# A change to a kernel

A Trainium2 kernel in Tile. Each change is traced through the code before it is run; then its result is given, and at the end why.

## The inputs

From the reference program:

~~~python
D_MODEL = 1024
BATCH = 1
SEQ = 256
DEPTH = 2
DEC_BATCH = 8
DEC_SEQ = 4
PAST_LEN = 2048
PAGE_SIZE = 128
HEAD_DIM = 128
DN_HEADS = 4
DN_DK = HEAD_DIM
DN_DV = HEAD_DIM
DN_QKV = 2 * DN_HEADS * DN_DK + DN_HEADS * DN_DV
CONV_W = 4
RET_HEADS = 4
RET_DK = HEAD_DIM
RET_DV = HEAD_DIM
RET_WIDTH = RET_HEADS * RET_DV
ROPE_BASE = 10000.0
ML_HEADS = 4
ML_DK = HEAD_DIM
ML_DV = HEAD_DIM
ML_WIDTH = ML_HEADS * ML_DV
D_FF = 4 * D_MODEL
CHUNK = 64
DEEPNORM_ALPHA = (2 * DEPTH) ** 0.25
DEEPNORM_BETA = (8 * DEPTH) ** -0.25
LN_EPS = 1e-5
RMS_EPS = 1e-6
PROJ_SIZES = (DN_QKV, DN_HEADS * DN_DV, DN_HEADS, DN_HEADS,
              RET_HEADS * RET_DK, RET_HEADS * RET_DK, RET_WIDTH, RET_WIDTH,
              ML_HEADS * ML_DK, ML_HEADS * ML_DK, ML_WIDTH, ML_WIDTH, ML_HEADS, ML_HEADS,
              3 * D_MODEL)
PROJ_WIDTH = sum(PROJ_SIZES)
kernel_name = 'hybrid_deltanet_retention_mlstm_step'
~~~

The reference program's inputs, by name, type and shape:

~~~text
x_prompt: float32 [1, 256, 1024]
x_sample: float32 [8, 4, 1024]
state_dn_conv: float32 [2, 8, 3, 1536]
state_dn_S: float32 [2, 8, 4, 128, 128]
state_ret_R: float32 [2, 8, 4, 128, 128]
state_ml_C: float32 [2, 8, 4, 128, 128]
state_ml_n: float32 [2, 8, 4, 128]
state_ml_m: float32 [2, 8, 4]
w_in: float32 [2, 1024, 9232]
dn_conv_w: float32 [2, 4, 1536]
dn_A_log: float32 [2, 4]
dn_dt_bias: float32 [2, 4]
dn_norm_w: float32 [2, 128]
ml_i_bias: float32 [2, 4]
ml_f_bias: float32 [2, 4]
ml_norm_w: float32 [2, 512]
w_br_a: float32 [2, 512, 1024]
w_br_b: float32 [2, 512, 1024]
w_br_c: float32 [2, 512, 1024]
w_out: float32 [2, 1024, 1024]
ln1_g: float32 [2, 1024]
ln1_b: float32 [2, 1024]
w_ff1: float32 [2, 1024, 4096]
w_ff2: float32 [2, 4096, 1024]
ln2_g: float32 [2, 1024]
ln2_b: float32 [2, 1024]
~~~

## The kernel

This version passes the check below. Parts that the changes do not touch are left out, as marked.

~~~python
from contextlib import nullcontext
import numpy as np
import concourse.bass as bass
import concourse.tile as tile
from concourse import mybir
from concourse._compat import with_exitstack
F32 = mybir.dt.float32
F32R = mybir.dt.float32r
BF16 = mybir.dt.bfloat16
I32 = mybir.dt.int32
AF = mybir.ActivationFunctionType
ALU = mybir.AluOpType
AX = mybir.AxisListType
PSUM = bass.MemoryType.PSUM
DRAM = bass.MemoryType.DRAM
AHEAD_IN = (0, 0, 0, 0, 1, 2, 3, 4, 5)
AHEAD_FF = (0, 0, 0, 0, 0, 0, 0, 0, 5)
GROUP = 3
FILL_C = (3, 3, 2, 3)
FILL_T = (12, 8, 8)
FILL_M = (4, 4, 4)
FILL_Q = (72, 8, 8, 2)
FILL_X = (8, 11, 10, 9, 8, 8, 10, 10, 9)
P = 128
D = 1024
T = 288
TP = 256
NB = 8
NS = 4
H = 4
L = 2
DFF = 4096
ALPHA = (2 * L) ** 0.25
LN_EPS = 1e-5
RMS_EPS = 1e-6
PAST = 2048
BIG = 1e30
SEG = {}
# ... lines 39 to 44 left out
CVW = 315
SB0 = 259
CONST = {}
_W = 0
# ... lines 49 to 54 left out
CONST_W = _W
def host_consts():
    c = np.zeros((P, CONST_W), np.float32)
    def put(n, a):
        o, s = CONST[n]
        c[:, o:o + s] = a
    half = 64
    e = np.linspace(0.0, 1.0, half, dtype=np.float32)
    inv = (np.float32(1.0) / np.power(10000.0, e.astype(np.float64)).astype(np.float32)).astype(np.float32)
    pos = np.concatenate([np.arange(TP), np.tile(PAST + np.arange(NS), NB)]).astype(np.float32)
# ... lines 65 to 79 left out
    hh, tok = np.arange(P) // 32, np.arange(P) % 32
    bb, tt = tok // NS, tok % NS
    same = (hh[:, None] == hh[None, :]) & (bb[:, None] == bb[None, :])
# ... lines 83 to 137 left out
    eye16 = np.tile(np.eye(16, dtype=np.float32).reshape(1, 256), (72, 1))
    return c, m.reshape(P, -1), sel, lgam, np.eye(P, dtype=np.float32), eye16
CHUNKS = ("dq", "dk", "dv", "z", "rq", "rk", "rv", "rg", "mq", "mk", "mv", "mo", "g")
# ... lines 141 to 145 left out
VECS = {}
_V = 0
# ... lines 148 to 151 left out
VEC_W = _V
def tiles_of(w, kt, cw):
    l, k, n = w.shape
    w = w.reshape(l, k // (kt * P), kt, P, n // cw, cw)
    return np.ascontiguousarray(w.transpose(0, 1, 4, 3, 2, 5)).reshape(l, k // (kt * P), n // cw, P, kt * cw)
# ... lines 157 to 175 left out
        st = i[n].reshape(L, 4, 8, P, P).transpose(0, 1, 3, 2, 4)
# ... lines 177 to 180 left out
    def put(n, a):
        o, s = VECS[n]
        v[:, :, o:o + s] = a
# ... lines 184 to 200 left out
OUTS = (("y", (P, 8 * T)), ("o_conv", (L, P, 12 * 27)), ("p_S", (L, P, 512)), ("p_R", (L, P, 512)),
# ... lines 202 to 209 left out
    ps = [asc(r[k].reshape(L, P, H, P).transpose(0, 2, 1, 3)).reshape(L, 1, H, P, P) for k in ("p_S", "p_R", "p_C")]
# ... lines 211 to 218 left out
def tile_trunk(ctx, tc, a):
    nc = tc.nc
    GAM4 = host_consts()[3]
    V, S, G, PE, SP = nc.vector, nc.scalar, nc.gpsimd, nc.tensor, nc.sync
    def pool(name, bufs, **k):
        return ctx.enter_context(tc.tile_pool(name=name, bufs=bufs, **k))
    cp = pool("cp", 1)
    wp = pool("wp", 4)
    xp = pool("xp", 1)
    bp = pool("bp", 16)
# ... lines 229 to 235 left out
    def nm(s):
        cnt[0] += 1
        return f"{s}_{cnt[0]}"
    def B(name, dt=F32):
        return bp.tile([P, 1260], dt, tag="B", name=nm(name))
    def u9(tl):
        return tl[:, :1152].rearrange("p (u s) -> p u s", s=P)
    def h4(tl):
        return tl[:, :1152].rearrange("p (h t) -> p h t", t=T)
    def HT(name, dt=F32):
        return hp.tile([P, 512], dt, tag="H", name=nm(name))
    def R(name, dt=F32):
        return rp.tile([P, T], dt, tag="R", name=nm(name))
    def PX(name):
        return pmx.tile([P, 512], F32, tag="px", name=nm(name))
    def PM(name):
        return pmm.tile([P, 512], F32, tag="pm", name=nm(name))
    def K(name, *shape, dt=F32, bufs=None):
        kw = {} if bufs is None else {"bufs": bufs}
        return kp.tile([P] + list(shape), dt, tag=name, name=nm(name), **kw)
    XF = xp.tile([P, 8, T], F32, tag="XF", name=nm("XF"))
    XH = xp.tile([P, 8, T + 2], F32R, tag="XH", name=nm("XH"))
    XL = xp.tile([P, 8, T + 2], F32R, tag="XL", name=nm("XL"))
    ones = cp.tile([P, P], F32, name="ones")
    V.memset(ones, 1.0 / 128.0)
    QM = [cp.tile([P, H, T], F32, name=f"QM{i}") for i in range(2)]
    for m_ in QM:
        G.memset(m_, 0.0)
    RB = cp.tile([P, T], F32R, name="RB")
    V.memset(RB.bitcast(F32), 0.0)
    vec = cp.tile([P, L, VEC_W], F32, name="vec")
    ident = cp.tile([P, P], F32, name="ident")
    cst = cp.tile([P, CONST_W], F32, name="cst")
    msk = cp.tile([P, 7, P], BF16, name="msk")
    selr = cp.tile([P, 8], F32, name="selr")
    sel = cp.tile([P, 8], F32R, name="sel")
    def C(n):
        o, s_ = CONST[n]
        return cst[:, o:o + s_]
    def VEC(l, n_, i, n=1):
        o = VECS[n_][0] + i
        return vec[:, l, o:o + n]
    def split(dst_h, dst_l, src, scale=None):
        if scale is None:
            S.copy(dst_h, src)
            V.tensor_tensor(dst_l, src, dst_h.bitcast(F32), op=ALU.subtract)
        else:
            S.activation(dst_h, src, AF.Copy, scale=scale)
            V.scalar_tensor_tensor(dst_l, src, scale, dst_h.bitcast(F32), op0=ALU.mult, op1=ALU.subtract)
    class Stream:
        def __init__(self, blocks, KT):
            self.blocks, self.KT, self.after = list(blocks), KT, None
            self.ready = []
        def get(self, where="W", parts=1):
            if not self.ready:
                KT = self.KT
                sw = 1024 // KT
                r = wp.tile([P, KT, sw], F32, tag="wr", name=nm("wr"))
# ... lines 294 to 297 left out
                if where == "W":
                    hi = wp.tile([P, KT, sw], F32R, tag="wh", name=nm("wh"), bufs=3)
                    lo = wp.tile([P, KT, sw], F32R, tag="wl", name=nm("wl"), bufs=3)
# ... lines 301 to 308 left out
    def mm3(ps, hi, lo, xh, xl, start=True, stop=True):
        KT = len(xh)
        for k in range(KT):
            PE.matmul(ps, hi[:, k, :], xh[k], start=start and k == 0, stop=False)
            PE.matmul(ps, hi[:, k, :], xl[k], start=False, stop=False)
            PE.matmul(ps, lo[:, k, :], xh[k], start=False, stop=stop and k == KT - 1)
    def mm3_group(pss, tiles, xh, xl, ks=range(8)):
        for k in ks:
            for ps, (hi, lo) in zip(pss, tiles):
                PE.matmul(ps, hi[:, k, :], xh[k], start=k == 0, stop=False)
                PE.matmul(ps, hi[:, k, :], xl[k], start=False, stop=False)
                PE.matmul(ps, lo[:, k, :], xh[k], start=False, stop=k == 7)
# ... lines 321 to 323 left out
        V.tensor_scalar(y.bitcast(I32), x.bitcast(I32), 1, None, op0=ALU.logical_shift_right)
        V.tensor_scalar(y.bitcast(I32), y.bitcast(I32), -1, 0x5F1FFFF9, op0=ALU.mult, op1=ALU.add)
        V.tensor_tensor(t_, y, y, op=ALU.mult)
        V.tensor_tensor(t_, t_, x, op=ALU.mult)
        V.tensor_scalar(t_, t_, -0.703952253, 0.703952253 * 2.38924456, op0=ALU.mult, op1=ALU.add)
        V.tensor_tensor(y, y, t_, op=ALU.mult)
        V.tensor_tensor(t_, y, y, op=ALU.mult)
        V.tensor_tensor(t_, t_, x, op=ALU.mult)
        u_ = f("rsu")
        V.tensor_scalar(u_, t_, 0.375, -1.25, op0=ALU.mult, op1=ALU.add)
        V.tensor_tensor(u_, u_, t_, op=ALU.mult)
        V.scalar_tensor_tensor(out, u_, 1.875, y, op0=ALU.add, op1=ALU.mult)
    def bc(col, n):
        return col.unsqueeze(2).to_broadcast([col.shape[0], col.shape[1], n])
    def bcm(m, n):
        return m.unsqueeze(1).to_broadcast([P, n, m.shape[1]])
    GRP = ((0, 4), (4, 8), (8, 9))
    def transpose9(src_p, src_s, evac):
        for g, (u0, u1) in enumerate(GRP):
            ps = PX("tp")
            for u in range(u0, u1):
                src = src_p(u // 4, u % 4) if u < 8 else src_s
                PE.transpose(ps[:, (u - u0) * P:(u - u0 + 1) * P], src, ident)
            evac(u0, u1, ps[:, :(u1 - u0) * P].rearrange("p (u s) -> p u s", s=P))
    ps = PX("warm")
# ... lines 349 to 356 left out
            tiles0 = [first_st.get("B", 2)]
    def in_stream(l, seg, n):
        return Stream([a["w_in"][l, CH0[seg] + i] for i in range(n)], 8)
    def gate_weights(l):
        gw = R("gw")[:, :TP].rearrange("p (k c) -> p k c", k=8)
        SP.dma_start(gw.rearrange("p k c -> p (k c)"), a["w_gate"][l])
        return gw
    def prefetch_in(l):
        sk, sv = in_stream(l, "dk", 4), in_stream(l, "dv", 4)
        got, gw = [], []
        def at(f):
            if f == 2:
                gw.append(gate_weights(l))
            n = AHEAD_IN[f]
            while len(got) < n:
                got.append((sk if len(got) < 4 else sv).get("B"))
            return got[:GROUP], (got[GROUP:], sv, gw[0] if gw else None)
        return at
    tiles0 += [first_st.get("B", 2), first_st.get("B", 2)]
# ... lines 376 to 378 left out
        ps = PM("pj")
# ... lines 380 to 382 left out
    for l in range(L):
        xh = [XH[:, k, :T] for k in range(8)]
        xl = [XL[:, k, :T] for k in range(8)]
        later = []
        def tick(n=1):
            while later and n:
                later.pop(0)()
                n -= 1
        def proj(seg, fn, st=None, done=(), n=4):
            st = in_stream(l, seg, n) if st is None else st
            for j in range(n):
                if j < len(done):
                    fn(j, done[j])
                    continue
                hi, lo = st.get()
                ps = PM("pj")
                mm3(ps[:, :T], hi, lo, xh, xl)
                fn(j, ps[:, :T])
                tick()
        class Filler:
            def __init__(self, seg, ev):
                self.st, self.ev, self.j, self.k = in_stream(l, seg, 4), ev, 0, 0
                self.done = self.then = None
# ... lines 406 to 428 left out
        def paced(fill, ms, f):
            if not ms:
                return f()
            with tc.issue_after(pe_last[0].ins):
                ins = fill(0, ms)
            with tc.issue_after(ins.ins) if ins is not None else nullcontext():
                return f()
        pe_last = [None]
        tiles, st_dv, gw = first[1]
        tiles = tiles + [st_dv.get()]
# ... lines 439 to 448 left out
        def silu_gate(seg, fill=False):
            ZG = h4(B("ZG"))
            def ev(j, ps):
                S.activation(ZG[:, j, :], ps, AF.Tanh, scale=0.5)
                V.scalar_tensor_tensor(ZG[:, j, :], ZG[:, j, :], 1.0, ps, op0=ALU.add, op1=ALU.mult)
            if fill:
                return ZG, Filler(seg, ev)
            proj(seg, ev)
            return ZG
        def tproj(seg, scale=None, fill=False):
            X_ = h4(B(seg))
            def ev(j, ps):
                if scale is None:
                    S.copy(X_[:, j, :], ps)
                else:
                    S.activation(X_[:, j, :], ps, AF.Copy, scale=scale)
            if fill:
                return X_, Filler(seg, ev)
            proj(seg, ev)
            return X_
        def sample_of(X_, name):
            s_ = K(name, H, 32, bufs=1)
            V.tensor_copy(s_, X_[:, :, TP:T])
            return s_.rearrange("p h t -> p (h t)")
        def rotary(X_):
            Y_ = h4(B("rot"))
            SP.dma_start(Y_[0:64], X_[64:128])
            SP.dma_start(Y_[64:128], X_[0:64])
            V.tensor_tensor(X_, X_, bcm(C("cos"), 4), op=ALU.mult)
            V.tensor_tensor(Y_, Y_, bcm(C("sin"), 4), op=ALU.mult)
            V.tensor_tensor(X_, X_, Y_, op=ALU.add)
            return X_
# ... lines 481 to 483 left out
        def conv_group(gi, seg, st=None, done=()):
            CV = B("CV")
# ... lines 486 to 490 left out
            def ev(j, ps):
                S.copy(cv[:, j, 3:SB0], ps[:, :TP])
                S.copy(cvs[:, j, :, 3:7], ps[:, TP:T].rearrange("p (b t) -> p b t", t=NS))
# ... lines 494 to 498 left out
            CO = B("CO")
# ... lines 500 to 502 left out
            for j in range(4):
                S.activation(co[:, j, :n], cv[:, j, 0:n], AF.Copy, scale=VEC(l, "conv", gi * 4 + j))
                for w in range(1, 4):
                    V.scalar_tensor_tensor(co[:, j, :n], cv[:, j, w:w + n], VEC(l, "conv", 12 * w + gi * 4 + j),
# ... lines 507 to 513 left out
        GT = R("GT")
        ps = PX("gate")
        for k in range(8):
            q = 32 * (k % 4)
            PE.matmul(ps[q:q + 32, :T], gw[:, k, :], XF[:, k, :], start=k < 4, stop=k >= 4, tile_position=(0, q))
        gp = R("gp")
        S.copy(gp, ps[:, :T])
        ps = PX("gate")
        for q in range(4):
            PE.matmul(ps[32 * q:32 * q + 32, :T], C("gsel")[:, 4 * q:4 * q + 32], gp, start=True, stop=True,
                      tile_position=(0, 32 * q))
        S.activation(GT, ps[:, :T], AF.Identity, bias=VEC(l, "gb", 0))
        conv_group(1, "dk", None, dn_[:4])
        conv_group(2, "dv", st_dv, dn_[4:])
        conv_group(0, "dq")
        if l == 0:
            SP.dma_start(cst[:, c0:], a["c_f32"][:, c0:])
        sc = K("sc", 1)
        V.memset(sc, -1.0)
# ... lines 533 to 539 left out
        U = R("U")
        V.tensor_scalar(U, GT, C("sgn"), None, op0=ALU.mult)
        E_ = R("E")
        S.activation(E_, U, AF.Abs)
        S.activation(E_, E_, AF.Exp, scale=-1.0)
        den = R("den")
        V.tensor_scalar(den, E_, 2.0, None, op0=ALU.add)
        V.reciprocal(den, den)
        V.tensor_tensor(E_, E_, den, op=ALU.mult)
        s2 = den
        V.tensor_tensor(s2, E_, E_, op=ALU.mult)
# ... lines 551 to 554 left out
        V.scalar_tensor_tensor(pl, pl, 1.0, E_, op0=ALU.add, op1=ALU.mult)
        V.tensor_scalar(U, U, 0.0, None, op0=ALU.max)
        V.scalar_tensor_tensor(U, pl, 2.0, U, op0=ALU.mult, op1=ALU.add)
        V.tensor_scalar(U, U, sc, None, op0=ALU.mult)
        CS = R("CS")
        V.tensor_tensor_scan(CS, C("rm"), U, 0.0, op0=ALU.mult, op1=ALU.add)
        Fr, gc = CS[32:36], CS[64:68]
        IT = R("IT")
# ... lines 563 to 567 left out
        V.tensor_scalar(ax_[:, 0:1], ax_[:, 0:1], 0.0, None, op0=ALU.max)
        V.tensor_tensor(ax_[:, TP::NS], ax_[:, TP::NS], VEC(l, "mrow", 0, NB)[32:36], op=ALU.max)
        Mt = R("M")
        Mr = Mt[32:36]
# ... lines 572 to 574 left out
        LB = R("LB")
        def s84(ap):
            return ap[:, TP:T].rearrange("p (b t) -> p b t", t=NS)
        g_p = gc[:, :TP].rearrange("p (c t) -> p c t", t=P)
        V.tensor_copy(LB[64:68, :TP].rearrange("p (c t) -> p c t", t=P), g_p[:, :, P - 1:P].to_broadcast([4, 2, P]))
        V.tensor_copy(s84(LB[64:68]), s84(gc)[:, :, 3:4].to_broadcast([4, NB, NS]))
        V.tensor_copy(LB[32:36, :TP], Mr[:, TP - 1:TP].to_broadcast([4, TP]))
        V.tensor_copy(s84(LB[32:36]), s84(Mr)[:, :, 3:4].to_broadcast([4, NB, NS]))
        V.tensor_tensor(RS2[32:36], LB[64:68], gc, op=ALU.subtract)
# ... lines 584 to 586 left out
        mo_ = K("mo", 9)
        V.tensor_tensor(mo_[32:36, 0:1], Fr[:, TP - 1:TP], Mr[:, TP - 1:TP], op=ALU.add)
        V.tensor_tensor(mo_[32:36, 1:9], Fr[:, TP + 3::NS], Mr[:, TP + 3::NS], op=ALU.add)
        rc_ = R("rc")
        V.tensor_copy(rc_[0:4], gc)
# ... lines 592 to 602 left out
        V.memset(dv_, 0.0)
        S.activation(dv_[64:68], gc[:, TP + 3::NS], AF.Exp)
        V.tensor_tensor(dv_[32:36], VEC(l, "mrow", 0, NB)[32:36], Mr[:, TP + 3::NS], op=ALU.subtract)
        S.activation(dv_[32:36], dv_[32:36], AF.Exp)
        for i in range(2):
            V.tensor_tensor(dr[:, i], C("dsel").rearrange("p (i b h) -> p i b h", i=2, b=NB)[:, i],
                            dv_.unsqueeze(2).to_broadcast([P, NB, H]), op=ALU.mult)
        fill(FILL_C[0])
        ps = PX("dec")
        PE.matmul(ps[:, :64], ones, dr.rearrange("p i b h -> p (i b h)"), start=True, stop=True)
        fill(FILL_C[1])
        DEC = K("DEC", 2, 32)
        V.tensor_scalar(DEC.rearrange("p i x -> p (i x)"), ps[:, :64], 128.0, None, op0=ALU.mult)
        COL = K("COL", 8, 9)
        ps = PX("colp")
# ... lines 618 to 625 left out
        ps = PX("cols")
        for i, RS in enumerate((RS1, RS2)):
            rep = K("rep", 4, 32)
            V.tensor_copy(rep, RS[:, TP:T].unsqueeze(1).to_broadcast([P, 4, 32]))
            PE.transpose(ps[:, i * P:(i + 1) * P], rep.rearrange("p r t -> p (r t)"), ident)
        fill(FILL_C[3])
# ... lines 632 to 635 left out
        V.tensor_copy(rep.rearrange("p q (r s) -> p q r s", s=8),
                      RS2[:, TP:T].rearrange("p (q s) -> p q s", s=8).unsqueeze(2).to_broadcast([P, 4, 4, 8]))
        PE.transpose(ps[:, 2 * P:3 * P], rep.rearrange("p r t -> p (r t)"), ident)
        WX = K("WX", 2, H)
        S.activation(WX, ps[:, 2 * P:3 * P].rearrange("p (y x) -> p y x", x=32)[:, 1:3, 0:H], AF.Exp)
        EC = K("EC", 6, 9)
# ... lines 642 to 645 left out
        ngc, hb, be = cd[:, 0, :], cd[:, 1, :], cd[:, 2, :]
        V.tensor_scalar(ngc, gcol, -1.0, None, op0=ALU.mult)
        V.tensor_scalar(hb, beta, 0.5, None, op0=ALU.mult)
        V.tensor_tensor(be, beta, egc, op=ALU.mult)
# ... lines 650 to 652 left out
        KP, KS = u9(B("KP")), u9(B("KS"))
        def ev_k(u0, u1, ps):
            S.activation(KS[:, u0:u1], ps, AF.Square)
            if u0 < 8:
                V.tensor_tensor(KP[:, u0:u1], ps, bc(egl[:, u0:u1], P), op=ALU.mult)
# ... lines 658 to 666 left out
        V.tensor_tensor(be, be, br2, op=ALU.mult)
        V.tensor_tensor(br2, br2, beta, op=ALU.mult)
        def kt(u):
            return cs_ if u == 8 else co[:, u % 4, (u // 4) * P:(u // 4 + 1) * P]
# ... lines 671 to 677 left out
        QS = u9(B("QS"))
# ... lines 679 to 684 left out
        def mm4(name, lhs, rhs, u0=0, u1=4):
            ps = PX(name)
            for u in range(u0, u1):
                pe_last[0] = PE.matmul(ps[:, (u - u0) * P:(u - u0 + 1) * P], lhs(u), rhs(u), start=True, stop=True)
            return ps[:, :(u1 - u0) * P].rearrange("p (u s) -> p u s", s=P)
        def row_blocks():
            r_ = h4(B("RBD", F32R))
            V.tensor_tensor(r_, RB.bitcast(F32).unsqueeze(1).to_broadcast([P, H, T]),
                            selr[:, 0:4].unsqueeze(2).to_broadcast([P, H, T]), op=ALU.mult)
            return r_
        RBD = row_blocks()
        def rowmask(base, m, c):
            ps = PX("rm")
            if m is not None:
                PE.matmul(ps, msk[:, 0, :], bcm(msk[:, m, :], 4), start=True, stop=False)
            PE.matmul(ps.rearrange("p (h t) -> p h t", t=P), sel[:, base:base + 1].to_broadcast([P, P]),
                      RBD[:, :, c * P:(c + 1) * P], start=m is None, stop=True)
            return ps.rearrange("p (h t) -> p h t", t=P)
        def rowmask_s(base, m):
            ps = PX("rms")
            PE.matmul(ps[:, :P], msk[:, 0, :], msk[:, m, :], start=True, stop=False)
            PE.matmul(ps[:, :P].rearrange("p (h t) -> p h t", t=32), sel[:, base:base + 1].to_broadcast([P, P]),
                      RBD[:, :, TP:T], start=False, stop=True)
            return ps[:, :P]
        E2, E1 = u9(B("E2")), u9(B("E1"))
# ... lines 710 to 720 left out
        ps = rowmask_s(4, 4)
        S.activation(E2[:, 8], ps, AF.Exp, bias=ngc[:, 8:9])
        ps = rowmask_s(4, 5)
        S.activation(E1[:, 8], ps, AF.Exp, bias=gcol[:, 8:9], scale=-1.0)
        MM = E1
# ... lines 726 to 737 left out
        ps = PX("KQs")
        PE.matmul(ps[:, :P], cs_, cs_q, start=True, stop=True)
        V.tensor_tensor(E2[:, 8], E2[:, 8], ps[:, :P], op=ALU.mult)
        PT = E2
        md = dp.tile([P, 9, P], F32, tag=f"md{l}", name=f"md{l}")
        qd = dp.tile([8, 16, 9, 16], F32, tag=f"qd{l}", name=f"qd{l}")
        SP.dma_start(md, MM)
        MC = R("MC")[:, :256].rearrange("p (i j) -> p i j", j=16)
        XC = R("XC")[:, :256].rearrange("p (i j) -> p i j", j=16)
        SP.dma_start(XC[:72].rearrange("p i j -> p (i j)"), a["c_eye"])
        for b in range(8):
            SP.dma_start(MC[9 * b:9 * b + 9], md[16 * b:16 * b + 16, :, 16 * b:16 * b + 16].rearrange("i u j -> u i j"))
        TC = R("TC")
        for j in range(15):
# ... lines 752 to 756 left out
        for b in range(8):
            SP.dma_start(qd[b].rearrange("i u j -> u i j"), XC[9 * b:9 * b + 9])
        qc = R("qc")[:, :144].rearrange("p (u j) -> p u j", j=16)
        SP.dma_start(qc, qd.rearrange("b i u j -> (b i) u j"))
        E32 = B("E32")[:, :1024].rearrange("p (u s) -> p u s", s=P)
        V.tensor_tensor(E32, MM[:, :8], bcm(C("m32"), 8), op=ALU.mult)
        E128 = MM
        V.tensor_tensor(E128[:, :8], MM[:, :8], bcm(C("m128"), 8), op=ALU.mult)
        def qmask(qs_ap, i):
            m_ = QM[i]
            V.tensor_copy(m_.rearrange("p h (b w) -> p h b w", w=36)[:, :, :, 0:NS],
                          qs_ap.rearrange("p (h b t) -> p h b t", h=H, b=NB))
            return m_
        def load_state(name, q, w=P):
            t_ = B("S")[:, :8 * w]
            SP.dma_start(t_, a[name][l, q])
            return t_.rearrange("p (i v) -> p i v", v=w)
        def cross(ps, qm, st, q, w=P):
            for i in range(8):
                b, h = 2 * q + i // 4, i % 4
                PE.matmul(ps[32 * h:32 * h + 32, :w], qm[:, h, 32 * b:32 * b + 32], st[:, i, :],
                          start=b == 0, stop=b == NB - 1, tile_position=(0, 32 * h))
        def stack(src, side, w=None):
            x = HT("sx")
# ... lines 781 to 787 left out
            if w is None:
                S.copy(hi, ps)
                S.activation(xb, ps, AF.Copy, scale=b_)
            else:
                V.tensor_tensor(xb.rearrange("p (h s) -> p h s", s=P), ps.rearrange("p (h s) -> p h s", s=P), bc(w, P),
                                op=ALU.mult)
                S.copy(hi, xb)
                S.activation(xb, xb, AF.Copy, scale=b_)
            V.scalar_tensor_tensor(hi, hi.bitcast(F32), c_, xb, op0=ALU.mult, op1=ALU.add)
            return hi
        def kexp(src):
            return stack(src, 0).rearrange("p (h k) -> p h k", h=H)
        def vexp(src, w):
            v_ = stack(src, 1, w).rearrange("p (h v) -> p h v", h=H)
            m_ = B("vx", F32R)[:, :1024].rearrange("p (h b v) -> p h b v", h=H, b=2)
            for b_ in range(2):
                S.activation(m_[:, :, b_, :], v_.bitcast(F32), AF.Copy, scale=C("stk")[:, 4 + b_:5 + b_])
            return m_
        def update(sts_, kx, vx, dec, out):
            pre = not isinstance(dec, list)
            sts_ = [t_[:, :, :P] for t_ in sts_]
            s4s = [t_.rearrange("p (b h) v -> p b h v", h=H) for t_ in sts_]
            def half(hh):
                pss = [PX("up") for _ in range(4)]
                if pre:
                    for q in range(4):
                        for b in range(2):
                            for h in (2 * hh, 2 * hh + 1):
                                i = 8 * q + 4 * b + h
                                S.activation(s4s[q][:, b, h, :], s4s[q][:, b, h, :], AF.Copy, scale=dec[:, i:i + 1])
                ins = None
                for h in (2 * hh, 2 * hh + 1):
                    for q in (3, 2, 1, 0):
                        with tc.issue_after(ins.ins) if ins is not None else nullcontext():
                            ins = PE.matmul(pss[q][:, (h % 2) * TP:(h % 2) * TP + TP], kx[32 * q:32 * q + 32, h, :],
                                            vx[32 * q:32 * q + 32, h].rearrange("p b v -> p (b v)"),
                                            start=True, stop=True, tile_position=(32 * q, 0))
                for q in (3, 2, 1, 0):
                    pv = pss[q].rearrange("p (h b v) -> p b h v", b=2, v=P)
                    if pre:
                        s_ = s4s[q][:, :, 2 * hh:2 * hh + 2, :]
                        V.tensor_tensor(s_, s_, pv, op=ALU.add)
                    else:
                        for h in (2 * hh, 2 * hh + 1):
                            V.scalar_tensor_tensor(s4s[q][:, :, h, :], s4s[q][:, :, h, :], dec[h], pv[:, :, h % 2, :],
                                                   op0=ALU.mult, op1=ALU.add)
                    if hh:
                        SP.dma_start(out[l, q].rearrange("p (i v) -> p i v", v=P), sts_[q])
            return [lambda: half(0), lambda: half(1)]
        OBs = [None] * 3
        def finish(OT, sig, gate, w, bi, u0, u1):
            n = u1 - u0
            O_ = OT[:, u0:u1]
            OB = OBs[bi] = gate
            ss = K(f"fss{n}", n)
            sq = u9(B("sq"))[:, :n] if n > 1 else K("sq1", 1, P)
            S.activation(sq, O_, AF.Square)
            V.tensor_reduce(ss, sq, axis=AX.X, op=ALU.add)
            if sig is not None:
                V.tensor_tensor(ss, ss, sig[:, u0:u1], op=ALU.mult)
                V.tensor_tensor(ss, ss, sig[:, u0:u1], op=ALU.mult)
            V.tensor_scalar(ss, ss, 1.0 / P, RMS_EPS, op0=ALU.mult, op1=ALU.add)
            r_ = K(f"fr{n}", n)
            rsqrt(r_, ss, [n])
            if sig is not None:
                V.tensor_tensor(r_, r_, sig[:, u0:u1], op=ALU.mult)
            V.tensor_scalar(r_, r_, 0.5, None, op0=ALU.mult)
            V.tensor_tensor(O_, O_, bc(r_, P), op=ALU.mult)
            def rest():
                for c in ((0, 1) if n > 1 else (2,)):
                    ps = PX("tp")
                    if c < 2:
                        for h in range(H):
                            PE.transpose(ps[:, h * P:(h + 1) * P], OT[:, 4 * c + h], ident)
                        sl = slice(c * P, (c + 1) * P)
                        p_ = ps.rearrange("p (h t) -> p h t", t=P)
                    else:
                        PE.transpose(ps[:, :P], OT[:, 8], ident)
                        sl = slice(TP, T)
                        p_ = ps[:, :P].rearrange("p (h t) -> p h t", t=32)
                    if w is not None:
                        V.scalar_tensor_tensor(OB[:, :, sl], p_, w, gate[:, :, sl], op0=ALU.mult, op1=ALU.mult)
                    else:
                        V.tensor_tensor(OB[:, :, sl], p_, gate[:, :, sl], op=ALU.mult)
            return rest
# ... lines 873 to 875 left out
        RK = u9(B("RK"))
        transpose9(lambda c, h: rk[:, h, c * P:(c + 1) * P], rks,
                   lambda u0, u1, ps: V.tensor_tensor(RK[:, u0:u1], ps, bc(C("kdec")[:, u0:u1], P), op=ALU.mult))
        def blocks3(kt, ks, qt, qs, evac):
            for i, (s_, t_) in enumerate(((0, 0), (1, 1), (0, 1))):
                evac(i, mm4("sc", lambda u: kt[:, u, s_ * P:(s_ + 1) * P], lambda u: qt[:, u, t_ * P:(t_ + 1) * P]))
            ps = PX("scs")
            PE.matmul(ps[:, :P], ks, qs, start=True, stop=True)
            evac(3, ps[:, :P].unsqueeze(1))
        RP = [HT("RP").rearrange("p (u s) -> p u s", s=P) for _ in range(3)] + [K("RPs", 1, P)]
# ... lines 886 to 888 left out
        RV = u9(B("RV"))
        transpose9(lambda c, h: rv[:, h, c * P:(c + 1) * P], rvs, lambda u0, u1, ps: S.copy(RV[:, u0:u1], ps))
        qm = qmask(rqs, 0)
        vx, kx = vexp(rvs, C("stk")[:, 6:10]), kexp(rks)
        OR = u9(B("OR"))
        ps = mm4("o0", lambda u: RP[0][:, u], lambda u: RV[:, u])
        S.copy(OR[:, 0:4], ps)
        ps = PX("o1")
        for h in range(H):
            PE.matmul(ps[:, h * P:(h + 1) * P], RP[2][:, h], RV[:, h], start=True, stop=False)
            PE.matmul(ps[:, h * P:(h + 1) * P], RP[1][:, h], RV[:, 4 + h], start=False, stop=True)
        S.copy(OR[:, 4:8], ps.rearrange("p (u s) -> p u s", s=P))
        gg, fill = silu_gate("rg", True)
        fin_rp = finish(OR, None, gg, None, 1, 0, 8)
        ps = PX("R2")
        for h in range(H):
            for c in range(2):
                PE.matmul(ps[:, h * P:(h + 1) * P], RK[:, 4 * c + h], RV[:, 4 * c + h], start=c == 0, stop=c == 1)
        ro = HT("ro").rearrange("p (u s) -> p u s", s=P)
        S.copy(ro, ps.rearrange("p (u s) -> p u s", s=P))
        G.dma_start(a["p_R"][l], ro.rearrange("p h v -> p (h v)"))
        fill(8)
        ps = PX("rcr")
        rts = []
        for q in range(4):
            rts.append(load_state("state_ret_R", q))
            cross(ps, qm, rts[q], q)
        later += update(rts, kx, vx, GAM4, a["s_R"])
        t2 = K("smp", P, bufs=3)
        S.activation(t2, ps[:, :P], AF.Copy, scale=C("qdec"))
        ps = PX("ros")
        PE.matmul(ps[:, :P], RP[3][:, 0], RV[:, 8], start=True, stop=True)
        V.tensor_tensor(OR[:, 8], t2, ps[:, :P], op=ALU.add)
        fill(32)
        zg, fill = silu_gate("z", True)
        zfill = fill
        mq, fill.then = tproj("mq", fill=True)
        fill(0, FILL_Q[0])
        fin_rp()
        fin_r = finish(OR, None, gg, None, 1, 8, 9)
        QL = u9(B("QL"))
        V.tensor_tensor(QL.rearrange("p u (k j) -> p u k j", j=16), qc.unsqueeze(2).to_broadcast([P, 9, 8, 16]),
                        C("cm16").rearrange("p (k j) -> p k j", j=16).unsqueeze(1).to_broadcast([P, 9, 8, 16]),
# ... lines 932 to 941 left out
        NT = E32
# ... lines 943 to 947 left out
        def solve(c, R0):
# ... lines 949 to 953 left out
            X = V0
            for it in range(3):
# ... lines 956 to 959 left out
                X = Xn
            return X
        fin_r()
        OT = u9(B("OT"))
        X0 = solve(0, R9[:, 0:4])
        ps = paced(fill, FILL_X[3], lambda: mm4("S1", lambda u: KP[:, u], lambda u: X0[:, u]))
        S1 = HT("S1").rearrange("p (u s) -> p u s", s=P)
        S.copy(S1, ps)
        ps = mm4("O0", lambda u: PT[:, u], lambda u: X0[:, u])
        S.copy(OT[:, 0:4], ps)
        ps = mm4("kS", lambda u: kt(4 + u), lambda u: S1[:, u])
        tmp = HT("tmp").rearrange("p (u s) -> p u s", s=P)
        V.tensor_tensor(tmp, ps, bc(be[:, 4:8], P), op=ALU.mult)
        V.tensor_tensor(R9[:, 4:8], R9[:, 4:8], tmp, op=ALU.subtract)
        ps = mm4("qS", lambda u: co_q[:, u, P:TP], lambda u: S1[:, u])
        qs_ = HT("qs").rearrange("p (u s) -> p u s", s=P)
        V.tensor_tensor(qs_, ps, bc(egc[:, 4:8], P), op=ALU.mult)
        X1 = solve(1, R9[:, 4:8])
        ps = paced(fill, FILL_X[8], lambda: mm4("O1", lambda u: PT[:, 4 + u], lambda u: X1[:, u]))
        V.tensor_tensor(OT[:, 4:8], qs_, ps, op=ALU.add)
        ps = mm4("S2", lambda u: KP[:, 4 + u], lambda u: X1[:, u])
        S2 = HT("S2").rearrange("p (u s) -> p u s", s=P)
        for h in range(H):
            V.scalar_tensor_tensor(S2[:, h], S1[:, h], egl1[:, h:h + 1], ps[:, h], op0=ALU.mult, op1=ALU.add)
        G.dma_start(a["p_S"][l], S2.rearrange("p h v -> p (h v)"))
        while zfill.j < 4:
            fill(1)
        fin_dp = finish(OT, rqk[:, 0], zg, VEC(l, "dnn", 0), 0, 0, 8)
        km, qm = qmask(cs_, 0), qmask(cs_q, 1)
        kx = kexp(cs_)
        fill(64)
        mqs = sample_of(mq, "cs0")
        mk = tproj("mk", scale=float(P) ** -0.5)
        mks = sample_of(mk, "cs1")
        mv = tproj("mv")
        mvs = sample_of(mv, "cs2")
        fin_dp()
        MK = u9(B("MK"))
        transpose9(lambda c, h: mk[:, h, c * P:(c + 1) * P], mks,
                   lambda u0, u1, ps: V.tensor_tensor(MK[:, u0:u1], ps, bc(ekw[:, u0:u1], P), op=ALU.mult))
        MP = [HT("MP").rearrange("p (u s) -> p u s", s=P) for _ in range(3)] + [K("MPs", 1, P)]
        RBD = row_blocks()
        for i, (s_, t_, m) in enumerate(((0, 0, 3), (1, 1, 3), (0, 1, None))):
            ps = rowmask(5, m, t_)
            for h in range(H):
                S.activation(MP[i][:, h], ps[:, h], AF.Exp, bias=acol[:, 4 * s_ + h:4 * s_ + h + 1], scale=-1.0)
        ps = rowmask_s(5, 6)
        S.activation(MP[3][:, 0], ps, AF.Exp, bias=acol[:, 8:9], scale=-1.0)
        blocks3(mk, mks, mq, mqs, lambda i, ps: V.tensor_tensor(MP[i], MP[i], ps, op=ALU.mult))
        W1 = P + 1
        MV = B("MV")[:, :9 * W1].rearrange("p (u s) -> p u s", s=W1)
# ... lines 1011 to 1013 left out
        OM = u9(B("OM"))
        dn = K("dn", 9)
        def px3(name):
            return PX(name)[:, :3 * W1].rearrange("p (u s) -> p u s", s=W1)
# ... lines 1018 to 1021 left out
        for i, tm in enumerate(terms):
            for h in range(H):
                o_ = bk[i][:, h, :] if h < 3 else ps4[:, i, :]
                for n_, (m_, u0) in enumerate(tm):
                    PE.matmul(o_, m_[:, h + (u0 if i == 2 else 0)], MV[:, h + u0], start=n_ == 0,
                              stop=n_ == len(tm) - 1)
            o_, d_ = ((OM[:, 0:4], dn[:, 0:4]), (OM[:, 4:8], dn[:, 4:8]), (mo2, nn[:, 0:4]))[i]
            S.copy(o_[:, 0:3], bk[i][:, :, :P])
            V.tensor_copy(d_[:, 0:3], bk[i][:, :, P])
        for i, (o_, d_) in enumerate(((OM[:, 0:4], dn[:, 0:4]), (OM[:, 4:8], dn[:, 4:8]), (mo2, nn[:, 0:4]))):
            S.copy(o_[:, 3], ps4[:, i, :P])
            V.tensor_copy(d_[:, 3:4], ps4[:, i, P:W1])
        G.dma_start(a["p_C"][l], mo2.rearrange("p h v -> p (h v)"))
        def den_(u0, u1):
            S.activation(dn[:, u0:u1], dn[:, u0:u1], AF.Abs)
            V.tensor_tensor(dn[:, u0:u1], dn[:, u0:u1], emm[:, u0:u1], op=ALU.max)
            V.reciprocal(dn[:, u0:u1], dn[:, u0:u1])
# ... lines 1039 to 1046 left out
        for q in range(4):
            st = load_state("state_dn_S", q)
            sts.append(st)
            cross(psk, km, st, q)
            cross(psq, qm, st, q)
        t1 = K("smp", W1, bufs=3)[:, :P]
        V.tensor_scalar(t1, psk[:, :P], be[:, 8:9], None, op0=ALU.mult)
        V.tensor_tensor(R9[:, 8], R9[:, 8], t1, op=ALU.subtract)
        t2 = K("smp", W1, bufs=3)[:, :P]
        S.activation(t2, psq[:, :P], AF.Copy, scale=egc[:, 8:9])
        MG = h4(B("mgate"))
        def ev_mo(j, ps):
            S.activation(MG[:, j, :], ps, AF.Tanh, scale=0.5)
            V.tensor_scalar(MG[:, j, :], MG[:, j, :], 1.0, VEC(l, "mln", j), op0=ALU.add, op1=ALU.mult)
        st_mo = in_stream(l, "mo", 4)
        def mo_tile(j):
            hi, lo = st_mo.get()
            ps = PM("pj")
            mm3(ps[:, :T], hi, lo, xh, xl)
            ev_mo(j, ps[:, :T])
        mo_tile(0)
        ps = PX("Xs")
# ... lines 1069 to 1072 left out
        ps = PX("Os")
        PE.matmul(ps[:, :P], PT[:, 8], Xs, start=True, stop=True)
        V.tensor_tensor(OT[:, 8], t2, ps[:, :P], op=ALU.add)
        ps = PX("XsT")
        PE.matmul(ps[:, :P], R9[:, 8], Q16[:, 8], start=True, stop=True)
        XsT = K("smp", W1, bufs=3)[:, :P]
        V.tensor_copy(XsT, ps[:, :P])
        vx = vexp(XsT, WX[:, 0])
        fin_d = finish(OT, rqk[:, 0], zg, VEC(l, "dnn", 0), 0, 8, 9)
        mo_tile(2)
        mo_tile(3)
        fin_mp = finish(OM, dn, MG, None, 2, 0, 8)
        later += update(sts, kx, vx, DEC[:, 0], a["s_S"])
        qm_m = qmask(mqs, 0)
        ps = PX("mcr")
        cts = []
        for q in range(4):
            cts.append(load_state("state_ml_C", q, W1))
            cross(ps, qm_m, cts[q], q, w=W1)
        later += update(cts, kx_m, vx_m, DEC[:, 1], a["s_C"])
        t2 = K("smp", W1, bufs=3)
        S.activation(t2, ps[:, :W1], AF.Copy, scale=ews[:, 8:9])
        ps = PX("mos")
        PE.matmul(ps[:, :W1], MP[3][:, 0], MV[:, 8], start=True, stop=True)
        V.tensor_tensor(OM[:, 8], t2[:, :P], ps[:, :P], op=ALU.add)
        V.tensor_tensor(dn[:, 8:9], t2[:, P:W1], ps[:, P:W1], op=ALU.add)
        den_(8, 9)
        fin_m = finish(OM, dn, MG, None, 2, 8, 9)
        G.dma_start(a["o_m"][l], mo_[32:36, :])
        MG_ = [h4(B("mg")) for _ in range(2)]
        for n_, (bi, wn) in enumerate(((1, "w_br_b"), (0, "w_br_a"), (2, "w_br_c"))):
            TG = [h4(B("tg")) for _ in range(2)]
            st = Stream([a["w_in"][l, CH0["g"] + 8 * bi + i] for i in range(8)], 8)
            for j in range(8):
                hi, lo = st.get()
                ps = PM("pg")
                mm3(ps[:, :T], hi, lo, xh, xl)
                S.activation(TG[j // 4][:, j % 4, :], ps[:, :T], AF.Tanh, scale=0.5)
                if n_ == 0:
                    tick()
                    if j in (0, 1, 4):
                        {0: fin_d, 1: fin_mp, 4: fin_m}[j]()
            OH, OL = h4(B("OH", F32R)), h4(B("OL", F32R))
            split(OH, OL, OBs[bi])
            st = Stream([a[wn][l, i] for i in range(4)], 4)
            for j in range(8):
                hi, lo = st.get()
                ps = PM("br")
                mm3(ps[:, :T], hi, lo, [OH[:, k, :] for k in range(4)], [OL[:, k, :] for k in range(4)])
                gt = TG[j // 4][:, j % 4, :]
                mg = MG_[j // 4][:, j % 4, :]
                if n_ == 0:
                    V.scalar_tensor_tensor(mg, gt, 1.0, ps[:, :T], op0=ALU.add, op1=ALU.mult)
                else:
                    V.scalar_tensor_tensor(gt, gt, 1.0, ps[:, :T], op0=ALU.add, op1=ALU.mult)
                    V.tensor_tensor(mg, mg, gt, op=ALU.add)
        MH = [h4(B("mh", F32R)) for _ in range(2)]
        ML_ = [h4(B("ml", F32R)) for _ in range(2)]
        for f in range(8):
            split(MH[f // 4][:, f % 4, :], ML_[f // 4][:, f % 4, :], MG_[f // 4][:, f % 4, :], scale=0.5)
        def layer_norm(tiles, Y4, base0, shift, gname, bname, prefetch):
# ... lines 1134 to 1139 left out
            for f, ps in enumerate(tiles):
                y = Ys[f]
                if not last:
                    nxt(f)
                if f == 0:
# ... lines 1145 to 1155 left out
                    if not last:
                        nXH = xp.tile([P, 8, T + 2], F32R, tag="XH", name=nm("XH"))
                        nXL = xp.tile([P, 8, T + 2], F32R, tag="XL", name=nm("XL"))
                        gb = VEC(l, gname, 0, 16).rearrange("p (n f) -> p f n", n=2)
                        split(nXH[:, :, T:], nXL[:, :, T:], gb)
                else:
                    V.tensor_tensor(y, bases[f], ps, op=ALU.add)
                    t_ = R("sqt")
                    S.activation(t_, y, AF.Square)
                    if f < 7 or not last:
                        V.tensor_tensor(sd, sd, y, op=ALU.add)
                        V.tensor_tensor(sq_, sq_, t_, op=ALU.add)
                if f == 6:
                    p1, p2 = PX("p1"), PX("p2")
                    if last:
                        PE.matmul(p1[:, :T], ones, sd, start=True, stop=False)
                        PE.matmul(p2[:, :T], ones, sq_, start=True, stop=False)
                if not last:
                    split(nXH[:, f, :T], nXL[:, f, :T], y, scale=VEC(l, gname, f))
            if not last:
                nxt, nxt2 = nxt(8)
                pss = [(PM if i < 3 else PX)("g1") for i in range(len(nxt))]
# ... lines 1178 to 1183 left out
            else:
                PE.matmul(p1[:, :T], ones, sd, start=True, stop=True)
                PE.matmul(p2[:, :T], ones, sq_, start=True, stop=True)
            if not last:
                mm3_group(p_t, nxt, xh, xl, range(1, 8))
            mean, var, msq = sd, sq_, Cb
# ... lines 1190 to 1201 left out
            nXF = xp.tile([P, 8, T], F32, tag="XF", name=nm("XF"))
            for f in range(8):
                y = Ys[f]
                V.tensor_tensor(y, y, rstd, op=ALU.mult)
                if not last:
                    S.activation(nXH[:, f, :T], y, AF.Identity, bias=VEC(l, bname, f), scale=VEC(l, gname, f))
                if f in ((0, 2, 4, 6) if last else (3, 5, 7)):
                    S.activation(nXF[:, f, :], y, AF.Identity, bias=VEC(l, bname, f), scale=VEC(l, gname, f))
                else:
                    V.tensor_scalar(nXF[:, f, :], y, VEC(l, gname, f), VEC(l, bname, f), op0=ALU.mult, op1=ALU.add)
                if not last:
                    V.tensor_tensor(nXL[:, f, :T], nXF[:, f, :], nXH[:, f, :T].bitcast(F32), op=ALU.subtract)
                else:
                    SP.dma_start(a["y"][:, f * T:(f + 1) * T], nXF[:, f, :])
            XF, XH, XL = nXF, nXH, nXL
            if last:
                return (None, None, None)
            vals = []
            for p_ in pss:
# ... lines 1221 to 1225 left out
                S.activation(u_, u_, AF.Identity, bias=wgb[:, 1:2], scale=-1.0)
                vals.append(u_)
            return vals, nxt2, ins.ins
        def out_tiles():
# ... lines 1230 to 1243 left out
        def base_x(y, ps):
            V.scalar_tensor_tensor(y, XF[:, 0, :], ALPHA, ps, op0=ALU.mult, op1=ALU.add)
        def shift_x(Cb, ins):
            for f0, f1 in ((1, 3), (3, 5), (5, 8)):
                V.scalar_tensor_tensor(XF[:, f0:f1, :], XF[:, f0:f1, :], ALPHA, bcm(Cb, f1 - f0), op0=ALU.mult,
                                       op1=ALU.subtract)
            return [XF[:, f, :] for f in range(8)]
        def prefetch_ff():
            st = Stream([a["w_ff1"][l, i] for i in range(16)], 8)
            got = []
            def at(f):
                n = AHEAD_FF[f]
                while len(got) < n:
                    got.append(st.get("B"))
                return got[:GROUP], (got[GROUP:], st)
            return at
        YO = [h4(B("yo")) for _ in range(2)]
        pre, (pre2, ff_st), ff_after = layer_norm(out_tiles(), YO, base_x, shift_x, "ln1_g", "ln1_b", prefetch_ff)
        xh = [XH[:, k, :T] for k in range(8)]
        xl = [XL[:, k, :T] for k in range(8)]
        AC = [h4(B("ac")) for _ in range(2)]
        def ff_tiles():
            for half in range(2):
                FH = [h4(B("fh", F32R)) for _ in range(4)]
                FL = [h4(B("fl", F32R)) for _ in range(4)]
                def act(j, ps):
                    r_ = R("relu")
                    S.activation(r_, ps, AF.Relu)
                    V.scalar_tensor_tensor(r_, ps, 0.0, r_, op0=ALU.max, op1=ALU.mult)
                    split(FH[j // 4][:, j % 4, :], FL[j // 4][:, j % 4, :], r_)
                st = ff_st
                j0 = 0
                if half == 0:
                    tiles = pre2 + [st.get()]
                    st.after = ff_after
                    pss = [PX("f1") for _ in tiles]
                    mm3_group([p_[:, :T] for p_ in pss], tiles, xh, xl)
                    for j0, p_ in enumerate(pre + [p_[:, :T] for p_ in pss]):
                        act(j0, p_)
                    j0 += 1
# ... lines 1284 to 1292 left out
                for f0 in range(0, 8, 2):
                    fs = (f0, f0 + 1)
                    pss = {f: PM("f2") for f in fs}
                    for kg in range(2):
                        for f in fs:
                            hi, lo = Stream([a["w_ff2"][l, 2 * half + kg, f]], 8).get()
                            mm3(pss[f][:, :T], hi, lo, [FH[2 * kg + k // 4][:, k % 4, :] for k in range(8)],
                                [FL[2 * kg + k // 4][:, k % 4, :] for k in range(8)], start=kg == 0, stop=kg == 1)
                            if kg == 0:
                                continue
                            ac = AC[f // 4][:, f % 4, :]
                            if half == 0:
                                V.scalar_tensor_tensor(ac, XF[:, f, :], ALPHA, pss[f][:, :T], op0=ALU.mult, op1=ALU.add)
                            else:
                                yield pss[f][:, :T]
        def base_ff(y, ps):
            V.tensor_tensor(y, y, ps, op=ALU.add)
        def shift_ff(Cb, ins):
            for i, f0, f1 in ((0, 1, 4), (1, 0, 4)):
                V.tensor_tensor(AC[i][:, f0:f1, :], AC[i][:, f0:f1, :], bcm(Cb, f1 - f0), op=ALU.subtract)
            return [AC[f // 4][:, f % 4, :] for f in range(8)]
# ... lines 1314 to 1316 left out
def kernel(**inputs):
# ... lines 1318 to 1322 left out
    for n, v in arrays.items():
        a[n[3:]] = nc.dram_tensor(n, v.shape, mybir.dt.from_np(v.dtype), kind="ExternalInput").ap()
    for n, shape in OUTS:
        a[n] = nc.dram_tensor(f"out_{n}", shape, F32, kind="ExternalOutput").ap()
# ... lines 1327 to 1331 left out
~~~

## The check

Each version is built for the chip and then run in the instruction-level simulator with its race detector on. The run must end, and the outputs must be finite and agree with the reference within bounds. A version can fail by a data race, a semaphore race, a deadlock, NaN or inf, wrong values, a read of memory that it has not written, or a refusal by the build. The simulator fills memory that was never written with NaN and refuses most reads of bytes that still belong to an earlier tile. Tile gives a tile its slot at its first write; tiles of one tag take their slots in the order in which the code first writes them, while other ready work may be reordered; a deadlock over slots is found when the kernel is built.

## Change 1, to the kernel above

~~~diff
--- before.py
+++ after.py
@@ -913,7 +913,7 @@
         for q in range(4):
             rts.append(load_state("state_ret_R", q))
             cross(ps, qm, rts[q], q)
-        later += update(rts, kx, vx, GAM4, a["s_R"])
+        later_r = update(rts, kx, vx, GAM4, a["s_R"])
         t2 = K("smp", P, bufs=3)
         S.activation(t2, ps[:, :P], AF.Copy, scale=C("qdec"))
         ps = PX("ros")
@@ -989,6 +989,7 @@
         kx = kexp(cs_)
         fill(64)
         mqs = sample_of(mq, "cs0")
+        later += later_r
         mk = tproj("mk", scale=float(P) ** -0.5)
         mks = sample_of(mk, "cs1")
         mv = tproj("mv")
~~~

### Trace

1. The diff has two hunks.
 - Hunk 1: `later += update(rts, kx, vx, GAM4, a["s_R"])` becomes `later_r = update(...)`. The two closures (half 0, half 1) no longer enter `later` there. Tiles involved: `rts[0..3]` (tag B), `vx` (tag B), `kx` (tag H), four `PX("up")` per half, DRAM `s_R`.
 - Hunk 2: `later += later_r` after `mqs = sample_of(mq, "cs0")`, before `mk = tproj("mk", ...)`.

2. Are the closures bound to the right tiles? `kx = kexp(cs_)` and later `vx = vexp(XsT, ...)` rebind outer names, but `update(sts_, kx, vx, dec, out)` holds its own parameters, and `s4s` is built during the call. `later_r` is set in each layer before its use. Names are sound.

3. Are all the halves still emitted? `proj` calls `tick()` after each computed tile. `tproj("mk")` has n=4: the trip at j=0 pops half 0, j=1 pops half 1, j=2 and j=3 pop nothing if nothing else is queued. `mv` follows with four more. `s_R` gets all four DMAs, issued under `if hh:`, so no output is lost.

4. Reads against writes: `cross(ps, qm, rts[q], q)` reads the old state before the halves scale it by `S.activation(s4s[q]...)` or by `scalar_tensor_tensor`. The move only makes that write later, and the tile dependencies still order it. `GAM4` is a host list. `qm` is not used by `update`. No value changes.

5. What does the delay hold? `bp = pool("bp", 16)`, and `B()` gives every tile the tag "B", 16 slots. A slot is returned after its tile's last access. For `rts[0..3]` and the retention `vx`, that access is in half 1. These five slots now stay taken from `ps = PX("rcr")` until the second tile of `mk`.

6. Could the halves have run earlier before the change? Between the two places stand `fill(32)`, the `z` and `mq` fillers, both `solve` calls and `fill(64)`. `Filler.__call__` is partly left out; whether it calls `tick()` is not printed. If it does, the old halves ran inside `fill(32)`, where `rg` tiles finish; if not, the old order equals the new one. The slot count has to speak to that.

7. Count the B tiles live at the first write of `QL`, `V.tensor_tensor(QL.rearrange(...))`:
 - dk's `CO`, read later by `kt(4 + u)`: 1
 - dq's `CO`, read by `co_q[:, u, P:TP]`: 2
 - `KP`, read for S1 and S2: 3
 - `PT = E2`, read for O0, O1, Os: 4
 - `E128 = MM` (E1), masked for the solve: 5
 - `NT = E32`: 6
 - `R9`, nine units wide, too wide for a 512-column H tile (its allocation is left out): 7
 - `OR`, read by `fin_r()` later: 8
 - `gg`, kept as `OBs[1]`: 9
 - `ZG`: 10, and `mq`: 11
 - `rts`: 15, and `vx`: 16
 - `QL` itself: 17.
 That is one more than 16 slots.

8. Is some entry already free? `RK`, `RV`, `rq`, `rk`, `rv` and `RBD` are finished and not counted. `E128` has its reader in the left-out lines before `solve`, and `NT` has its readers in the left-out parts of `solve`. `R9` could lie in another pool, giving 16 at `QL`. Then `OT`, first written after `fin_r()` frees `OR`, again makes no more than 16. So the conclusion depends on one unseen allocation.

9. Check the old placement by the same count. While `rts[3]` loads: two `CO`, `KP`, `PT`, `E1`, `E32`, `R9`, `OR`, `gg`, `RV`, `vx` and four `rts` make 15. That fits. If the halves run in `fill(32)`, five slots return and `QL` stands at 12. If they did not, the passing kernel would hold 17 as well, which it cannot. The passing code is thus consistent with a filler that ticks, and then the move is a real delay.

10. Follow the shortage. `QL` (or a neighbour such as `OT`) needs a slot at first write. The slots of `rts` and `vx` return only after half 1, which is emitted after `mk` tiles. Writes of tag B go in code order, and `mk`'s own B tile comes after `QL` and `OT`. Half 0 itself awaits no `mk` data, but the `PX("up")` tiles are first written behind the PX tiles of the solve, which need `QL` and its products. That closes a cycle.

11. H tag: `kx` is also held across `S1`, `tmp`, `qs`, `S2` and the `stack` temporaries. The depth of `hp` is left out; this may add pressure of the same kind.

12. Weighing: values, names and ordering hold. The leading fault is slot exhaustion in tag B with a release that lies behind the waiting write. The forecast is a deadlock found at build, with a remaining chance that the filler never ticks, leaving the emission order unchanged.

Verdict before the run: it deadlocks (chance of passing: 27 in 100).

### Result

The version deadlocked.

~~~text
DeadlockException: Deadlock detected!
Tile XH_698_4493 (needed by I-4495, InstTensorCopy from kernel.py::280) is waiting for a slot of tag 'XH' of pool 'xp' (bufs=1); all of that tag's slots are held by XH_2_85.
Tile Q16_279_1839 (needed by I-1840, InstStreamTranspose from kernel.py::934) is waiting for a slot of tag 'B' of pool 'bp' (bufs=16); all of that tag's slots are held by CO_37_366, CO_69_626, E1_163_1149, E2_162_1148, E32_193_1375, KP_131_986, OR_221_1472, QL_278_1837, R9_145_1059, S_238_1558, S_239_1568, S_240_1578, S_241_1588, ZG_224_1489, ZG_256_1702, vx_216_1457.
Tile wh_320_2050 (needed by I-2052, InstTensorCopy from kernel.py::304) is waiting for a slot of tag 'wh' of pool 'wp' (bufs=3); all of that tag's slots are held by wh_282_1849, wh_295_1923, wh_305_1976.
Tile wr_362_2293 (needed by I-2294, InstDMACopy from kernel.py::297) is waiting for a slot of tag 'wr' of pool 'wp' (bufs=4); all of that tag's slots are held by wr_319_2048, wr_327_2094, wr_346_2185, wr_354_2237.
If the tiles on a line above must be live at the same time, raise bufs= for their tag or give some of them another tag.
  line 1328, in kernel: with tile.TileContext(nc) as tc:
~~~

## Why change 1 failed

Another version passed the same check. Against the failing version (the hunks that bear on the fault; 2 others are left out):

~~~diff
--- before.py
+++ after.py
@@ -824,16 +817,29 @@
                                             start=True, stop=True, tile_position=(32 * q, 0))
                 for q in (3, 2, 1, 0):
                     pv = pss[q].rearrange("p (h b v) -> p b h v", b=2, v=P)
-                    if pre:
-                        s_ = s4s[q][:, :, 2 * hh:2 * hh + 2, :]
-                        V.tensor_tensor(s_, s_, pv, op=ALU.add)
-                    else:
-                        for h in (2 * hh, 2 * hh + 1):
-                            V.scalar_tensor_tensor(s4s[q][:, :, h, :], s4s[q][:, :, h, :], dec[h], pv[:, :, h % 2, :],
-                                                   op0=ALU.mult, op1=ALU.add)
+                    s_ = s4s[q][:, :, 2 * hh:2 * hh + 2, :]
+                    V.tensor_tensor(s_, s_, pv, op=ALU.add)
                     if hh:
                         SP.dma_start(out[l, q].rearrange("p (i v) -> p i v", v=P), sts_[q])
-            return [lambda: half(0), lambda: half(1)]
+            def scale(q):
+                for b in range(2):
+                    for h in range(H):
+                        i = 8 * q + 4 * b + h
+                        S.activation(s4s[q][:, b, h, :], s4s[q][:, b, h, :], AF.Copy, scale=dec[:, i:i + 1])
+            return [(lambda q=q: scale(q)) for q in range(4)] + [lambda: half(0), lambda: half(1)]
+        def update_pair(st, q, kx, vx, out):
+            s4 = st.rearrange("p (b h) v -> p b h v", h=H)
+            for hh in range(2):
+                ps = PX("up")
+                for h in (2 * hh, 2 * hh + 1):
+                    o_ = ps[:, (h % 2) * TP:(h % 2) * TP + TP]
+                    PE.matmul(o_, kx[32 * q:32 * q + 32, h, :], vx[32 * q:32 * q + 32, h].rearrange("p b v -> p (b v)"),
+                              start=True, stop=True, tile_position=(32 * q, 0))
+                pv = ps.rearrange("p (h b v) -> p b h v", b=2, v=P)
+                for h in (2 * hh, 2 * hh + 1):
+                    V.scalar_tensor_tensor(s4[:, :, h, :], s4[:, :, h, :], GAM4[h], pv[:, :, h % 2, :],
+                                           op0=ALU.mult, op1=ALU.add)
+            SP.dma_start(out[l, q].rearrange("p (i v) -> p i v", v=P), st)
         OBs = [None] * 3
         def finish(OT, sig, gate, w, bi, u0, u1):
             n = u1 - u0
@@ -909,11 +915,10 @@
         G.dma_start(a["p_R"][l], ro.rearrange("p h v -> p (h v)"))
         fill(8)
         ps = PX("rcr")
-        rts = []
         for q in range(4):
-            rts.append(load_state("state_ret_R", q))
-            cross(ps, qm, rts[q], q)
-        later_r = update(rts, kx, vx, GAM4, a["s_R"])
+            st = load_state("state_ret_R", q)
+            cross(ps, qm, st, q)
+            later.append(lambda st=st, q=q, kx=kx, vx=vx: update_pair(st, q, kx, vx, a["s_R"]))
         t2 = K("smp", P, bufs=3)
         S.activation(t2, ps[:, :P], AF.Copy, scale=C("qdec"))
         ps = PX("ros")
@@ -989,7 +994,6 @@
         kx = kexp(cs_)
         fill(64)
         mqs = sample_of(mq, "cs0")
-        later += later_r
         mk = tproj("mk", scale=float(P) ** -0.5)
         mks = sample_of(mk, "cs1")
         mv = tproj("mv")
~~~

The build stops in the ordering stage over slots of tag B. Q16_279 needs a slot for its first write, and the 16 holders are CO twice, E1, E2, E32, KP, OR, QL, R9, S four times, ZG twice and vx. Five of them, S_238 to S_241 and vx_216, are the retention state tiles and the vx that `update` still has to read.

The change appends `later_r` only at `later += later_r`, after both solves. `proj` then calls `tick()` after each `mk` tile, so half 0 follows j=0 and half 1, the last user of all five, follows j=1. The first write of the B tile of `mk` stands behind Q16 in tag order, and the `PX("up")` tiles stand behind the PX tiles of the solve, which likely needs Q16 (most of its body is left out). If so, nothing can free these five slots first. The XH, wh and wr lines are likely the work queued behind.

The rules are that tag order is code order and that a slot returns after its last access. Before the change the halves were queued ahead of `fill(32)`, likely ticked inside the fillers, whose body is left out.

The repair cures the cycle: `later.append(lambda st=st, ...)` queues four entries ahead of `fill(32)`, `later += later_r` goes, and `update_pair` finishes each state tile on its own.

On a chip. The build stops while the instructions are being ordered, so no program exists and nothing reaches a chip.

The trace in hindsight. Steps 5 and 7 to 10 decided it. Step 7 counts "`ZG`: 10, and `mq`: 11" and "`QL` itself: 17". In the message `mq` holds no slot and QL_278 holds one: QL was the 16th, and Q16 the 17th. Step 9's "`QL` stands at 12", which subtracts five from that 17, should be 11. Step 5 says all five slots are taken "from `ps = PX("rcr")`", but `vexp` wrote vx earlier. Step 8 left the pool of `R9` open; the message puts it in B. Its claim that the conclusion depends on that one unseen allocation is false, since the trace never counts `Q16`, whose allocation is also left out and whose first write is the one that waits. Steps 6, 9 and 12 rested on the left-out `Filler.__call__`; that the moved version fails while the earlier one passes makes a ticking filler likely. Step 11's doubt about tag H is not in the message, and the passing version still holds `kx`, though likely for less time.

To carry over. When queued closures are moved later in a Tile kernel, list the tiles they still read and add those to the live tiles of the same tag at each first write between the old and the new place. Count a tile only from its first write, not from its `tile()` call.
